# Hybrid three-branch attention layer with gated merge and convolutional feed-forward block

A Trainium2 kernel in Tile, and a series of changes to it. Each change is traced through the code, then its result is given.

The kernel normalizes 512 rows of `x`, runs memory, sliding-window and MoBA attention heads, merges the three branches through tanh gates, and finishes with an up-projection, a causal convolution, a gated GELU and a Strassen-style down-projection. Most weights stream through `issue`, which loads a "raw" tile by DMA and splits it into a high and a low float32r part; each such product is then three matmuls, as in `mm3`. The head projections from `x` and the merges are generators in `Filler`, stepped between the stages of each attention head so that PE has other matmuls to issue. PE keeps the code's order through `manual_schedule`, and the vector and scalar engines do so as well until `opening.close()`. All other order comes from tracked tile accesses and from pool slots, where a tile holds its slot until its last accessor is done.

## The inputs

The reference program's inputs, by name, type and shape:

~~~text
x: float32 [1, 512, 1024]
mem: float32 [1, 256, 1024]
norm_mix_pre: float32 [1, 1024]
norm_mix_post: float32 [1, 1024]
norm_ffn_pre: float32 [1, 1024]
norm_ffn_post: float32 [1, 1024]
norm_mem: float32 [1, 1024]
w_in: float32 [1, 1024, 5888]
rel_bias: float32 [32, 16]
swa_sinks: float32 [1, 8]
w_mem_kv: float32 [1, 1024, 1024]
w_branch_moba: float32 [1, 512, 1024]
w_branch_swa: float32 [1, 512, 1024]
w_branch_mem: float32 [1, 512, 1024]
w_out: float32 [1, 1024, 1024]
w_ffn_up: float32 [1, 1024, 5632]
ffn_conv_w: float32 [1, 3, 5632]
ffn_conv_b: float32 [1, 5632]
w_ffn_down: float32 [1, 2816, 1024]
~~~

## The kernel

This version passes the check below.

~~~python
import math
from contextlib import ExitStack
import numpy as np
import concourse.bass as bass
import concourse.tile as tile
from concourse import mybir
from concourse.masks import make_identity
from concourse._compat import with_exitstack
F32 = mybir.dt.float32
F32R = mybir.dt.float32r
AF = mybir.ActivationFunctionType
ALU = mybir.AluOpType
AX = mybir.AxisListType
PSUM = bass.MemoryType.PSUM
DRAM = bass.MemoryType.DRAM
P = 128
SEQ = 512
D = 1024
KD = D // P
TT = SEQ // P
MEM_LEN = 256
FH = 2816
NF = FH // P
EPS = 1e-6
BIG = 1e30
VLEN = 640
EARLY = 4
NG = 5
NS = 4 * NG
C_QMB, C_KMB, C_VMB, C_QSW, C_KSW, C_QME = 0, 512, 1024, 1536, 2048, 2304
C_GMB, C_GSW, C_GME = 2816, 3840, 4864
@with_exitstack
def tile_hybrid_layer(
    ctx: ExitStack,
    tc: tile.TileContext,
    x, mem, norm_mix_pre, norm_mix_post, norm_ffn_pre, norm_ffn_post, norm_mem,
    w_in, rel_bias, swa_sinks, w_mem_kv, w_branch_moba, w_branch_swa, w_branch_mem,
    w_out, w_ffn_up, ffn_conv_w, ffn_conv_b, w_ffn_down,
    onehot, maskrow, out,
):
    nc = tc.nc
    act, dve, pool, pe, sp = nc.scalar, nc.vector, nc.gpsimd, nc.tensor, nc.sync
    x2, mem2, out2 = x[0], mem[0], out[0]
    win, wkv = w_in[0], w_mem_kv[0]
    cp = ctx.enter_context(tc.tile_pool(name="cp", bufs=1))
    wp = ctx.enter_context(tc.tile_pool(name="wp", bufs=3))
    mp = ctx.enter_context(tc.tile_pool(name="mp", bufs=2))
    pp = ctx.enter_context(tc.tile_pool(name="pp", bufs=2, space=PSUM))
    dr = ctx.enter_context(tc.tile_pool(name="dr", bufs=1, space=DRAM))
    ctx.enter_context(tc.manual_schedule(engines={mybir.EngineType.PE}))
    ap_stack = ExitStack()
    ap = ap_stack.enter_context(tc.tile_pool(name="ap", bufs=2))
    count = [0]
    def T(pool_, shape, dt, tag, bufs=None):
        count[0] += 1
        kw = {} if bufs is None else {"bufs": bufs}
        return pool_.tile(shape, dt, tag=tag, name=f"{tag}_{count[0]}", **kw)
    def PT(tag):
        return T(pp, [P, 512], F32, tag, {"pj": 2, "s": 3, "t": 2, "o": 1}[tag])
    def ring():
        return T(ap, [P, 512], F32R, "r", 23)
    def oring():
        return T(ap, [P, 512], F32R, "oT", 16)
    def tiny(n):
        return T(cp, [P, n], F32, f"tiny{n}", 12)
    def split(hi, lo, src, scale=None, eng=dve):
        if scale is None:
            act.activation(hi, src, AF.Copy)
            eng.tensor_tensor(lo, src, hi.bitcast(F32), op=ALU.subtract)
        else:
            act.activation(hi, src, AF.Copy, scale=scale)
            dve.scalar_tensor_tensor(lo, src, scale, hi.bitcast(F32), op0=ALU.mult, op1=ALU.subtract)
    stream = []
    units = {}
    issued = [0]
    on_pool = set()
    raws = {}
    def fetch(i):
        src = stream[i][0]
        k = src.shape[0] // P
        raws[i] = T(wp, [P, 1024], F32, "raw", 4)
        sp.dma_start(raws[i][:].rearrange("p (k c) -> p k c", k=k), src.rearrange("(k p) c -> p k c", p=P))
    def issue(upto):
        while issued[0] <= min(upto, len(stream) - 1):
            i = issued[0]
            src, into = stream[i]
            k, c = src.shape[0] // P, src.shape[1]
            if i not in raws:
                fetch(i)
            view = raws.pop(i)[:].rearrange("p (k c) -> p k c", k=k)
            if into is None:
                dst = [(T(wp, [P, 1024], F32R, "whi", 3)[:], T(wp, [P, 1024], F32R, "wlo", 3)[:])]
            else:
                dst = into()
            hi, lo = [], []
            n = max(1, k // len(dst))
            for j, (a, b) in enumerate(dst):
                a3, b3 = (w.rearrange("p (k c) -> p k c", k=n) for w in (a, b))
                part = view[:, j * n : (j + 1) * n, :] if k > 1 else view[:, :, j * c // len(dst) : (j + 1) * c // len(dst)]
                split(a3, b3, part, eng=pool if i in on_pool else dve)
                hi += [a3[:, q, :] for q in range(n)]
                lo += [b3[:, q, :] for q in range(n)]
            units[i] = (hi, lo)
            issued[0] += 1
    def block(src, into=None):
        stream.append((src, into))
        return len(stream) - 1
    def unit(i, ahead=2):
        issue(i + ahead)
        return units[i]
    def mm3(ps, wh, wl, xh, xl, start, stop):
        pe.matmul(ps, wh, xh, start=start, stop=False)
        pe.matmul(ps, wh, xl, start=False, stop=False)
        pe.matmul(ps, wl, xh, start=False, stop=stop)
    def product(idx, c0, act_h, act_l, kc, evac, n=SEQ, every=2, ahead=2):
        u = unit(idx, ahead)
        ps = PT("pj")
        for k in range(kc):
            mm3(ps[:, 0:n], u[0][k][:, c0 : c0 + P], u[1][k][:, c0 : c0 + P], act_h(k), act_l(k), k == 0, k == kc - 1)
            if (k + 1) % every == 0:
                if k == kc - 1:
                    evac(ps)
                yield
    class Filler:
        def __init__(self):
            self.tasks = []
            self.at = 0
            self.gen = None
        def add(self, name, *args, **kw):
            self.tasks.append((name, lambda: product(*args, **kw)))
        def add_gen(self, name, make):
            self.tasks.append((name, make))
        def step(self, n):
            for _ in range(n):
                for p_ in pending:
                    p_[0] += 1
                while self.at < len(self.tasks):
                    if self.gen is None:
                        self.gen = self.tasks[self.at][1]()
                    try:
                        next(self.gen)
                        break
                    except StopIteration:
                        self.gen = None
                        self.at += 1
        def until(self, name):
            last = max(i for i, t in enumerate(self.tasks) if t[0] == name)
            while self.at <= last:
                self.step(1)
    fill = Filler()
    pending = []
    def later(f):
        pending.append([0, f])
    def flush(age=2):
        while pending and pending[0][0] >= age:
            pending.pop(0)[1]()
    col = lambda c: block(win[:, c : c + P])
    def merge_blocks(gcol, wb, c2):
        return [col(gcol + (2 * c2 + j) * P) for j in range(2)] + [block(wb[:, c2 * 256 : c2 * 256 + 256])]
    def moba_blocks(pr):
        return [col(c + pr * P) for c in (C_KMB, C_QMB, C_VMB)]
    b_mem = [block(wkv[k * 256 : (k + 1) * 256, c : c + 512]) for c in (0, 512) for k in range(4)]
    b_qme = [col(C_QME + h * P) for h in range(4)]
    b_ksw, b_vsw = col(C_KSW), col(C_KSW + P)
    b_qsw = [col(C_QSW + pr * P) for pr in range(4)]
    b_gme = [merge_blocks(C_GME, w_branch_mem[0], c2) for c2 in range(4)]
    b_mb = [moba_blocks(0)]
    b_gsw = []
    for pr in range(1, 4):
        b_mb.append(moba_blocks(pr))
        b_gsw.append(merge_blocks(C_GSW, w_branch_swa[0], pr - 1))
    b_gsw.append(merge_blocks(C_GSW, w_branch_swa[0], 3))
    b_gmb = [merge_blocks(C_GMB, w_branch_moba[0], c2) for c2 in range(4)]
    b_up = [None] * (2 * NF)
    def up_block(i, into=None):
        c = i // 2 + NF * (i % 2)
        b_up[i] = block(w_ffn_up[0][:, c * P : (c + 1) * P], into)
    b_out = []
    out_home = {3: ring, 4: oring, 5: oring, 6: oring, 7: oring}
    for k in range(KD):
        home = out_home.get(k)
        b_out.append(block(w_out[0][k * P : (k + 1) * P, :], home and (lambda home=home: [(home()[:], home()[:]) for _ in range(2)])))
    up_block(0, lambda: [tuple(T(mp, [P, 1280], F32R, "P", 2)[:, 0:1024] for _ in range(2))])
    up_block(1, lambda: [tuple(T(ap, [P, 512], F32R, "pt", 5)[:] for _ in range(2)) for _ in range(2)])
    for i in range(2, 2 * NF):
        up_block(i)
    on_pool.update([b_mem[3], b_mem[4]] + b_up[:3])
    ident = T(cp, [P, P], F32, "ident")
    make_identity(nc, ident)
    opening = ExitStack()
    opening.enter_context(tc.manual_schedule(engines={mybir.EngineType.DVE, mybir.EngineType.Activation}))
    mem_t = [[T(mp, [P, 512], F32, "mx", 8)[:] for _ in range(2)] for _ in range(2)]
    gains = T(mp, [P, 512], F32, "gt", 2)
    first = [T(wp, [P, 1024], dt, tag, n) for dt, tag, n in ((F32, "raw", 4), (F32R, "whi", 3), (F32R, "wlo", 3))]
    halves = [slice(0, 512), slice(512, 1024)]
    def mem_rows_in(eng, t, h):
        eng.dma_start(mem_t[t][h], mem2[t * P : (t + 1) * P, halves[h]])
    sp_first = lambda k: wkv[k * P : (k + 1) * P, 0:512]
    act.dma_start(gains[0:8, 0:P], norm_mem[0].rearrange("(k p) -> k p", p=P))
    for t in range(2):
        mem_rows_in(sp, t, 0)
    for k in range(2):
        sp.dma_start(first[0][:, halves[k]], sp_first(k))
    for t in range(2):
        mem_rows_in(sp, t, 1)
    for i in range(1, 4):
        fetch(i)
    for j, g in enumerate((norm_mix_pre, norm_ffn_pre)):
        sp.dma_start(gains[32 + 8 * j : 40 + 8 * j, 0:P], g[0].rearrange("(k p) -> k p", p=P))
    issued[0] = 1
    units[0] = tuple([w[:, c] for c in halves] for w in first[1:])
    warm = PT("s")
    def keep_warm(n):
        for _ in range(n):
            pe.transpose(warm[:, 0:P], ident[:], ident[:])
    keep_warm(19)
    mhalf = T(cp, [P, 4], F32, "mhalf")
    pool.memset(mhalf[:], -0.5)
    def root(ss, r=None):
        v, r = tiny(1), tiny(1) if r is None else r
        dve.scalar_tensor_tensor(v[:], ss[:, 0:1], EPS, ss[:, 1:2], op0=ALU.add, op1=ALU.add)
        pool.tensor_tensor(r[:], v[:], mhalf[:, 0:1], op=ALU.pow)
        return r
    def rstd(halves, r=None):
        ss = tiny(2)
        junk = [T(mp, [P, 512], F32, "o", 3) for _ in range(2)]
        act.activation(junk[0][:], halves[0], AF.Square, scale=1.0 / math.sqrt(D), accum_out=ss[:, 0:1])
        dve.scalar_tensor_tensor(junk[1][:], halves[1], 1.0 / D, halves[1], op0=ALU.mult, op1=ALU.mult, accum_out=ss[:, 1:2])
        return root(ss, r)
    def norm_rows(halves):
        r = rstd(halves)
        dve.tensor_scalar(halves[0], halves[0], r[:], None, op0=ALU.mult)
        act.activation(halves[1], halves[1], AF.Copy, scale=r[:])
    def transposed(rows, k, tag, hi, lo, gcol):
        ps = PT(tag)
        n = len(rows) * P
        for t, halves in enumerate(rows):
            pe.transpose(ps[:, t * P : (t + 1) * P], halves[k // 4][:, (k % 4) * P : (k % 4 + 1) * P], ident[:])
        split(hi, lo, ps[:, 0:n], gam[:, gcol + k : gcol + k + 1])
    psg = PT("t")
    pe.transpose(psg[:, 0:8], gains[0:8, 0:P], ident[0:8, 0:8])
    gam = T(cp, [P, 24], F32, "gam")
    dve.tensor_copy(gam[:, 0:8], psg[:, 0:8])
    crow = ffn_conv_w.rearrange("l t (c p) -> (l t c) p", p=P)
    brow = ffn_conv_b.rearrange("l (c p) -> (l c) p", p=P)
    memT = [oring() for _ in range(KD)]
    mem_h = lambda k: memT[k][:, 0:MEM_LEN]
    mem_l = lambda k: memT[k][:, MEM_LEN:SEQ]
    k_me, v_me = {}, []
    mem_sc = [T(cp, [P, 1], F32, f"mem_sc{t}") for t in range(2)]
    mem_r = T(mp, [P, 512], F32, "gt", 2)
    ones = mem_r[:, MEM_LEN : MEM_LEN + P]
    pool.memset(ones, 1.0)
    diags = []
    def mem_row_scale(t):
        diag = T(mp, [P, 512], F32, "op", 2)
        dve.tensor_scalar(diag[:, 0:P], ident[:], rstd(mem_t[t], mem_sc[t])[:], None, op0=ALU.mult)
        diags.append(diag)
    def mem_rows():
        ps = PT("o")
        for t in range(2):
            pe.matmul(ps[:, t * P : (t + 1) * P], ones, diags[t][:, 0:P], start=True, stop=True)
        dve.tensor_copy(mem_r[:, 0:MEM_LEN], ps[:, 0:MEM_LEN])
    def scaled(ps):
        vs = T(mp, [P, 512], F32, "o", 3)
        dve.tensor_tensor(vs[:, 0:MEM_LEN], ps[:, 0:MEM_LEN], mem_r[:, 0:MEM_LEN], op=ALU.mult)
        return vs
    def keep_k_me(h):
        def f(ps):
            vs = scaled(ps)
            kt = ring()
            split(kt[:, 0:MEM_LEN], kt[:, MEM_LEN:SEQ], vs[:, 0:MEM_LEN])
            k_me[h] = kt
        return f
    def values_mem():
        banks = [PT("t") for _ in range(2)]
        for k in range(KD):
            u = unit(b_mem[4 + k // 2], 2)
            for t in range(2):
                xh, xl = mem_h(k)[:, t * P : (t + 1) * P], mem_l(k)[:, t * P : (t + 1) * P]
                pe.matmul(banks[t][:], xh, u[0][k % 2], start=k == 0, stop=False)
                pe.matmul(banks[t][:], xh, u[1][k % 2], start=False, stop=False)
                pe.matmul(banks[t][:], xl, u[0][k % 2], start=False, stop=k == KD - 1)
            if k == KD - 1:
                for t in range(2):
                    vh, vl = ring(), ring()
                    split(vh[:], vl[:], banks[t][:], mem_sc[t][:])
                    v_me.append((vh, vl))
            yield
    mem_turn = lambda k: transposed(mem_t, k, "tto"[k % 3], mem_h(k), mem_l(k), 0)
    kbank = [PT(tg) for tg in ("s", "s", "pj", "pj")]
    def keys_mem(k):
        u = units[b_mem[k // 2]]
        for h in range(4):
            c = slice(h * P, (h + 1) * P)
            mm3(kbank[h][:, 0:MEM_LEN], u[0][k % 2][:, c], u[1][k % 2][:, c], mem_h(k), mem_l(k), k == 0, k == KD - 1)
    for k in range(4):
        mem_turn(k)
        if k < 2:
            split(*(w[:, halves[k]] for w in (first[1], first[2], first[0])))
        elif k == 2:
            issue(1)
    keep_warm(8)
    x_t = []
    for t in range(TT):
        if t < 2:
            x_t.append([T(mp, [P, 512], F32, "mx", 8)[:] for _ in range(2)])
        else:
            xt = T(mp, [P, 1280], F32, "P", 2)
            x_t.append([xt[:, 0:512], xt[:, 512:1024]])
        for h in range(2):
            sp.dma_start(x_t[t][h], x2[t * P : (t + 1) * P, h * 512 : (h + 1) * 512])
    for k in range(KD):
        if k == KD - 1:
            mem_rows()
        keys_mem(k)
        if k < 4:
            mem_turn(k + 4)
        if k in (1, 3):
            issue(k // 2 + 2)
        if k == 4:
            psg2 = PT("t")
            pe.transpose(psg2[:, 0:16], gains[32:48, 0:P], ident[32:48, 32:48])
            dve.tensor_copy(gam[:, 8:24], psg2[:, 0:16])
        if k in (3, 4):
            mem_row_scale(k - 3)
        if k in (5, 6):
            norm_rows(x_t[k - 5])
    issue(4)
    norm_rows(x_t[2])
    for h in range(2):
        keep_k_me(h)(kbank[h])
    issue(5)
    for h in range(2, 4):
        keep_k_me(h)(kbank[h])
    norm_rows(x_t[3])
    opening.close()
    fill.add_gen("vme", values_mem)
    fill.step(2)
    hTh = T(mp, [P, KD, SEQ], F32R, "hT", 2)
    hTl = T(mp, [P, KD, SEQ], F32R, "hT", 2)
    ra, rb_ = T(mp, [P, 512], F32, "op", 2), T(mp, [P, 512], F32, "gt", 2)
    sp.dma_start(ra[:, 0:P], crow[0:P, :])
    sp.dma_start(rb_[0:4, 0:P], crow[P:132, :])
    sp.dma_start(rb_[4:48, 0:P], brow)
    for k in range(KD):
        transposed(x_t, k, "s", hTh[:, k, :], hTl[:, k, :], 8)
        if k < KD - 2:
            fill.step(1)
    psc = PT("o")
    pe.transpose(psc[:, 0:P], ra[:, 0:P], ident[:])
    pe.transpose(psc[:, P:176], rb_[0:48, 0:P], ident[0:48, 0:48])
    convw = T(cp, [P, 176], F32, "convw")
    dve.tensor_copy(convw[:], psc[:, 0:176])
    h_h = lambda k: hTh[:, k, :]
    h_l = lambda k: hTl[:, k, :]
    oh = T(mp, [P, 1280], F32, "P", 2)
    sp.dma_start(oh[:, 0:VLEN], onehot)
    rb = T(mp, [P, 512], F32, "o", 3)
    pool.memset(rb[:, 0:P], 0.0)
    sp.dma_start(rb[0:32, 0:16], rel_bias)
    mrow = T(mp, [P, 1280], F32, "P", 2)
    sp.dma_start(mrow[0:16, 0:VLEN], maskrow)
    sink = T(cp, [P, 8], F32, "sink")
    nsink = T(cp, [P, 8], F32, "nsink")
    sp.dma_start(sink[:], bass.AP(tensor=swa_sinks.tensor, offset=swa_sinks.offset, ap=[[0, P], [1, 8]]))
    bvec = dr.tile([16, VLEN], F32, name="bvec")
    def bias_rows():
        for c0, c1 in ((0, 512), (512, VLEN)):
            ps = PT("t")
            pe.matmul(ps[:, 0 : c1 - c0], rb[:, 0:P], oh[:, c0:c1], start=True, stop=True)
            dve.scalar_tensor_tensor(mrow[0:16, c0:c1], ps[0:16, 0 : c1 - c0], -1.0, mrow[0:16, c0:c1], op0=ALU.mult, op1=ALU.add)
        sp.dma_start(bvec[:], mrow[0:16, 0:VLEN])
    bias_tiles = {}
    def bias_tile(head):
        n = 512 if head < 8 else 256
        tb = T(ap, [P, 512], F32, "tb", 2)
        sp.dma_start(tb[:, 0:n], bass.AP(tensor=bvec.tensor, offset=bvec.offset + head * VLEN, ap=[[1, P], [1, n]]))
        bias_tiles[head] = tb
    got = {}
    def q_pair(name):
        def f(ps):
            qa, qb = ring(), ring()
            for q, s, o in ((qa, 0, 64), (qb, 64, 0)):
                act.activation(q[s : s + 64], ps[s : s + 64], AF.Copy, scale=-0.125)
                dve.scalar_tensor_tensor(q[o : o + 64], ps[s : s + 64], -0.125, q[s : s + 64].bitcast(F32), op0=ALU.mult, op1=ALU.subtract)
            got[name] = (qa, qb)
        return f
    def k_pair(name):
        def f(ps):
            res = []
            pr_ = ps[:, ::-1]
            for s, o in ((0, 64), (64, 0)):
                kh, kl = ring(), ring()
                act.activation(kh[s : s + 64], pr_[s : s + 64], AF.Copy)
                dve.tensor_tensor(kl[s : s + 64], pr_[s : s + 64], kh[s : s + 64].bitcast(F32), op=ALU.subtract)
                act.activation(kh[o : o + 64], kh[s : s + 64].bitcast(F32), AF.Copy)
                dve.tensor_copy(kl[o : o + 64], kl[s : s + 64].bitcast(F32))
                res.append((kh, kl))
            got[name] = res
        return f
    def v_pair(name):
        def f(ps):
            vs = T(mp, [P, 512], F32, "o", 3)
            act.activation(vs[:], ps[:, ::-1], AF.Copy)
            def turn():
                pt = PT("s")
                for b in range(TT):
                    pe.transpose(pt[:, b * P : (b + 1) * P], vs[:, b * P : (b + 1) * P], ident[:])
                p3 = pt[:].rearrange("p (b c) -> p b c", b=TT)
                res = []
                for j in range(2):
                    v3 = ring()[:].rearrange("p (b c) -> p b c", b=TT)
                    split(v3[:, :, 0:64], v3[:, :, 64:128], p3[:, :, j * 64 : (j + 1) * 64])
                    res.append(v3)
                got[name] = res
            later(turn)
        return f
    def normalize(pt_, offs, sums):
        rc = tiny(4)
        dve.reciprocal(rc[:], sums[:])
        for i, (o, n) in enumerate(offs):
            dve.tensor_scalar(pt_[:, o : o + n], pt_[:, o : o + n], rc[:, i : i + 1], None, op0=ALU.mult)
    def transpose_out(blocks):
        n = len(blocks) * P
        ps = PT("t")
        for i, b in enumerate(blocks):
            pe.transpose(ps[:, i * P : (i + 1) * P], b, ident[:])
        hi = T(ap, [P, 512], F32R, "pt", 5)
        lo = T(ap, [P, 512], F32R, "pt", 5)
        split(hi[:, 0:n], lo[:, 0:n], ps[:, 0:n])
        return hi, lo
    def pv(po, v3, b, o0, pair, m0, n, first=False, last=False):
        pe.matmul(po[:, o0 : o0 + n], v3[:, 3 - b, :], pair[0][:, m0 : m0 + n], start=first, stop=False, skip_group_check=True)
        pe.matmul(po[:, o0 : o0 + n], v3[:, 3 - b, :], pair[1][:, m0 : m0 + n], start=False, stop=last, skip_group_check=True)
    def o_half(po, opair, s):
        tmp = T(mp, [P, 512], F32, "o", 3)
        act.activation(tmp[0:64], po[64:128], AF.Copy)
        dve.tensor_tensor(opair[s : s + 64], po[0:64], tmp[0:64], op=ALU.add)
    def o_split(src):
        oh_, ol_ = oring(), oring()
        split(oh_[:], ol_[:], src)
        return oh_, ol_
    def self_scores(q, kk, i, k0, n, tb, dst, limit, mn, sm):
        ps = PT("s")
        for j in range(2):
            pe.matmul(ps[:, 0:n], q[:, i * P : (i + 1) * P], kk[j][:, k0 : k0 + n], start=j == 0, stop=j == 1)
        dve.tensor_tensor_reduce(dst, ps[:, 0:n], tb[:, 0:n], 1.0, limit, ALU.add, ALU.min, mn[:, i : i + 1])
        act.activation(dst, dst, AF.Exp, bias=mn[:, i : i + 1], scale=-1.0, accum_out=sm[:, i : i + 1])
    def moba_head(head, q, kk, v3, opair, s0):
        offs = [(0, 128), (128, 256), (384, 384), (768, 512)]
        p_ = T(mp, [P, 1280], F32, "P", 2)
        mn, sm = tiny(4), tiny(4)
        blk = lambda i, b: p_[:, offs[i][0] + (i - b) * P : offs[i][0] + (i - b + 1) * P]
        def score(i):
            o, n = offs[i]
            self_scores(q, kk, i, 512 - n, n, bias_tiles[head], p_[:, o : o + n], 3e38, mn, sm)
        for i in (3, 2, 1):
            score(i)
        yield
        score(0)
        normalize(p_, offs, sm)
        yield
        t0 = transpose_out([blk(i, 0) for i in range(4)])
        t1 = transpose_out([blk(1, 1), blk(2, 1), blk(3, 1), blk(3, 3)])
        yield
        po = PT("o")
        pv(po, v3, 0, 0, t0, 0, 512, first=True)
        t2 = transpose_out([blk(2, 2), blk(3, 2)])
        pv(po, v3, 1, 128, t1, 0, 384)
        pv(po, v3, 3, 384, t1, 384, 128)
        yield
        pv(po, v3, 2, 256, t2, 0, 256, last=True)
        o_half(po, opair, s0)
        yield
    def swa_head(head, q, kk, v3, opair, s0):
        offs = [(0, 128), (128, 256), (384, 256), (640, 256)]
        p_ = T(mp, [P, 1280], F32, "P", 2)
        mn, sm, es = tiny(4), tiny(4), tiny(4)
        blk = lambda i, b: p_[:, offs[i][0] + (i - b) * P : offs[i][0] + (i - b + 1) * P]
        def score(i):
            o, n = offs[i]
            self_scores(q, kk, i, (3 - i) * P, n, bias_tiles[8 + head], p_[:, o : o + n], nsink[:, head : head + 1], mn, sm)
        for i in (3, 2, 1):
            score(i)
        yield
        score(0)
        act.activation(es[:], mn[:], AF.Exp, bias=sink[:, head : head + 1])
        dve.tensor_tensor(sm[:], sm[:], es[:], op=ALU.add)
        normalize(p_, offs, sm)
        yield
        t0 = transpose_out([blk(0, 0), blk(1, 0), blk(2, 2), blk(3, 2)])
        t1 = transpose_out([blk(1, 1), blk(2, 1), blk(3, 3)])
        yield
        po = PT("o")
        pv(po, v3, 0, 0, t0, 0, 256, first=True)
        pv(po, v3, 2, 256, t0, 256, 256)
        pv(po, v3, 1, 128, t1, 0, 256)
        pv(po, v3, 3, 384, t1, 256, 128, last=True)
        o_half(po, opair, s0)
        yield
    def mem_head(h, q, kt, out_):
        qh, ql = q
        p_ = T(mp, [P, 1280], F32, "P", 2)
        mn, sm = tiny(4), tiny(4)
        for g in range(2):
            ps = PT("s")
            for j in range(2):
                isl = slice((2 * g + j) * P, (2 * g + j + 1) * P)
                dst = ps[:, j * 256 : (j + 1) * 256]
                pe.matmul(dst, qh[:, isl], kt[:, 0:256], start=True, stop=False)
                pe.matmul(dst, qh[:, isl], kt[:, 256:512], start=False, stop=False)
                pe.matmul(dst, ql[:, isl], kt[:, 0:256], start=False, stop=True)
            dve.tensor_reduce(mn[:, 2 * g : 2 * g + 2], ps[:].rearrange("p (a b) -> p a b", a=2), axis=AX.X, op=ALU.min)
            for j in range(2):
                i = 2 * g + j
                act.activation(p_[:, i * 256 : (i + 1) * 256], ps[:, j * 256 : (j + 1) * 256], AF.Exp, bias=mn[:, i : i + 1], scale=-1.0, accum_out=sm[:, i : i + 1])
            yield
        normalize(p_, [(i * 256, 256) for i in range(4)], sm)
        pts = [transpose_out([p_[:, i * 256 + b * P : i * 256 + (b + 1) * P] for i in range(4)]) for b in range(2)]
        yield
        po = PT("o")
        for b in range(2):
            mm3(po[:], v_me[b][0][:, h * P : (h + 1) * P], v_me[b][1][:, h * P : (h + 1) * P], pts[b][0][:], pts[b][1][:], b == 0, b == 1)
        out_.append(o_split(po[:]))
        yield
    def drive(gen, steps):
        for n in steps:
            next(gen)
            fill.step(n)
            flush()
        assert next(gen, None) is None
    merged, mT, gates = [], [], {}
    def add_merge(branch, c2, blocks, oT):
        def gate(j):
            def f(ps):
                g = T(mp, [P, 512], F32, "gt", 2)
                act.activation(g[:], ps[:], AF.Tanh, scale=0.5)
                gates[j] = g
            return f
        def mix(j):
            def f(ps):
                g, c = gates[j], 2 * c2 + j
                if branch == 0:
                    m = T(mp, [P, 512], F32, "mx", 8)
                    merged.append(m)
                    dve.scalar_tensor_tensor(m[:], g[:], 1.0, ps[:], op0=ALU.add, op1=ALU.mult)
                else:
                    dve.scalar_tensor_tensor(g[:], g[:], 1.0, ps[:], op0=ALU.add, op1=ALU.mult)
                    pool.tensor_tensor(merged[c][:], merged[c][:], g[:], op=ALU.add)
                if branch == 2:
                    mh, ml = ring(), ring()
                    split(mh[:], ml[:], merged[c][:], 0.5)
                    mT.append((mh, ml))
            return f
        for j in range(2):
            fill.add(f"gate{branch}_{2 * c2 + j}", blocks[j], 0, h_h, h_l, KD, gate(j))
        for j in range(2):
            fill.add(f"mix{branch}_{2 * c2 + j}", blocks[2], j * P, lambda k: oT[k][0][:], lambda k: oT[k][1][:], 4, mix(j))
    o_me, o_sw, o_mb = [], [], []
    def q_mem(h):
        def f(ps):
            qh, ql = ring(), ring()
            split(qh[:], ql[:], ps[:], -1.0 / math.sqrt(128.0))
            got[f"qme{h}"] = (qh, ql)
        return f
    add = lambda name, idx, evac: fill.add(name, idx, 0, h_h, h_l, KD, evac)
    for h in range(4):
        add(f"qme{h}", b_qme[h], q_mem(h))
    add("ksw", b_ksw, k_pair("ksw"))
    add("vsw", b_vsw, v_pair("vsw"))
    for pr in range(4):
        add(f"qsw{pr}", b_qsw[pr], q_pair(f"qsw{pr}"))
    fill.until("qme0")
    flush(0)
    fill.until("qme1")
    bias_rows()
    for h in range(4):
        fill.until(f"qme{h}")
        drive(mem_head(h, got[f"qme{h}"], k_me[h], o_me), (2, 3, 2, 1))
    bias_tile(8)
    dve.tensor_scalar(nsink[:], sink[:], -1.0, None, op0=ALU.mult)
    for c2 in range(4):
        add_merge(0, c2, b_gme[c2], o_me)
    def add_moba(pr):
        for nm, idx, kind in zip("kqv", b_mb[pr], (k_pair, q_pair, v_pair)):
            add(f"{nm}mb{pr}", idx, kind(f"{nm}mb{pr}"))
    add_moba(0)
    for pr in range(4):
        fill.until(f"qsw{pr}")
        flush(0)
        opair = T(mp, [P, 512], F32, "op", 2)
        for j in range(2):
            h = 2 * pr + j
            bias_tile(8 + h + 1 if h < 7 else 0)
            drive(swa_head(h, got[f"qsw{pr}"][j], got["ksw"][h // 4], got["vsw"][h // 4], opair, 64 * j), (2, 3, 2, 0))
        o_sw.append(o_split(opair[:]))
    for pr in range(1, 4):
        add_moba(pr)
        add_merge(1, pr - 1, b_gsw[pr - 1], o_sw)
    add_merge(1, 3, b_gsw[3], o_sw)
    for c2 in range(4):
        add_merge(2, c2, b_gmb[c2], o_mb)
    for pr in range(4):
        fill.until(f"vmb{pr}")
        if len(pending):
            fill.step(2)
            flush(0)
            fill.step(1)
        opair = T(mp, [P, 512], F32, "op", 2)
        for j in range(2):
            h = 2 * pr + j
            if h < 7:
                bias_tile(h + 1)
            drive(moba_head(h, got[f"qmb{pr}"][j], got[f"kmb{pr}"][j], got[f"vmb{pr}"][j], opair, 64 * j), (2, 3, 2, 1, 0))
        o_mb.append(o_split(opair[:]))
    fill.until("mix2_7")
    gpost = [T(ap, [P, 512], F32, "tb", 2) for _ in range(2)]
    for h in range(2):
        sp.dma_start(gpost[h][:], bass.AP(tensor=norm_mix_post.tensor, offset=norm_mix_post.offset + h * 512, ap=[[0, P], [1, 512]]))
    x1 = {}
    h1l = T(mp, [P, KD, SEQ], F32R, "hT", 2)
    h1h = T(mp, [P, KD, SEQ], F32R, "hT", 2)
    def residual(t):
        x1[t] = [T(mp, [P, 512], F32, "mx", 8) for _ in range(2)]
        for h in range(2):
            sp.dma_start(x1[t][h][:], x2[t * P : (t + 1) * P, h * 512 : (h + 1) * 512])
    def post_norm(banks, gain):
        ss = tiny(2)
        ys = []
        for h in range(2):
            junk = T(mp, [P, 512], F32, "o", 3)
            act.activation(junk[:], banks[h], AF.Square, scale=1.0 / math.sqrt(D), accum_out=ss[:, h : h + 1])
            if h:
                r = root(ss)
            y = T(mp, [P, 512], F32, "gt" if h else "op", 2)
            dve.tensor_tensor(y[:], banks[h], gain[h][:], op=ALU.mult)
            ys.append(y)
        return r, ys
    def mix_norm(t, banks):
        r, ys = post_norm([b[:] for b in banks], gpost)
        for h in range(2):
            dve.scalar_tensor_tensor(x1[t][h][:], ys[h][:], r[:], x1[t][h][:], op0=ALU.mult, op1=ALU.add)
        r2 = rstd([a[:] for a in x1[t]])
        for h in range(2):
            dve.tensor_scalar(ys[h][:], x1[t][h][:], r2[:], None, op0=ALU.mult)
        return [y[:] for y in ys]
    def h1_turn(half, rows, k, tag):
        c = slice(half * 256, half * 256 + 256)
        transposed(rows, k, tag, h1h[:, k, c], h1l[:, k, c], 16)
    def out_block(banks, k, t):
        hs, ls = units[b_out[k]]
        a = slice(t * P, (t + 1) * P)
        mh, ml = mT[k]
        for h in range(2):
            wh, wl = (w[h] if len(w) == 2 else w[0][:, h * 512 : (h + 1) * 512] for w in (hs, ls))
            st, end = k == 0, k == KD - 1
            pe.matmul(banks[h][:], mh[:, a], wh, start=st, stop=False)
            pe.matmul(banks[h][:], mh[:, a], wl, start=False, stop=False)
            pe.matmul(banks[h][:], ml[:, a], wh, start=False, stop=end)
    rows = [[], []]
    banks = [[PT(tg) for tg in tags] for tags in ("ss", "tt")]
    for k in range(KD):
        issue(b_out[k] + 2)
        out_block(banks[0], k, 0)
        if k < KD - 2:
            out_block(banks[1], k, 1)
        if 2 <= k < 2 + TT:
            residual(k - 2)
    rows[0].append(mix_norm(0, banks[0]))
    for k in range(KD - 2, KD):
        out_block(banks[1], k, 1)
    rows[0].append(mix_norm(1, banks[1]))
    last = [[PT("pj"), PT("pj")], [PT(tg) for tg in "so"]]
    for t in range(2, TT):
        for k in range(KD):
            out_block(last[t - 2], k, t)
            if t == TT - 1:
                h1_turn(0, rows[0], k, "t")
        rows[1].append(mix_norm(t, last[t - 2]))
    turn1 = lambda k: h1_turn(1, rows[1], k, "totstoto"[k])
    early = {}
    for i in range(EARLY):
        ps = PT("s" if i < 2 else "pj")
        u = units[b_up[i]] if i < 2 else unit(b_up[i], 1)
        for k in range(KD):
            mm3(ps[:, 0:256], u[0][k], u[1][k], h1h[:, k, 0:256], h1l[:, k, 0:256], k == 0, k == KD - 1)
            if i == EARLY - 1 and k >= KD - 3:
                turn1(k - (KD - 3))
        early[i] = (ps, u)
    turn1(3)
    ap_stack.close()
    fp = ctx.enter_context(tc.tile_pool(name="fp", bufs=2))
    c_tile = lambda: T(fp, [P, 512], F32, "c", 4)
    c_next = [c_tile()]
    gpair = [T(fp, [P, 4, 2, 256], F32, "G", NG) for _ in range(NG)]
    gsum = [T(fp, [P, 3, 512], F32, "S", NG - 1)[:] for _ in range(NG - 1)]
    grest = T(fp, [P, NF - NS, SEQ], F32, "gN", 1)
    def quarters(d):
        return [[gpair[d][:, 2 * c + r].rearrange("p j c -> p (j c)") for r in range(2)] for c in range(2)]
    def sums(d):
        (a11, a12), (a21, a22) = quarters(d)
        s1, s2, s4 = (gsum[d][:, i, :] for i in range(3))
        pool.tensor_tensor(s1, a21, a22, op=ALU.subtract)
        pool.tensor_tensor(s2, s1, a11, op=ALU.subtract)
        pool.tensor_tensor(a21, a11, a21, op=ALU.subtract)
        pool.tensor_tensor(s4, a12, s2, op=ALU.add)
    def up_products(i):
        if i in early:
            ps, u = early[i]
            a = 256
        else:
            u = unit(b_up[i])
            ps = PT("t" if i < EARLY + 2 else "pj")
            a = 0
        for k in range(KD):
            mm3(ps[:, a:512], u[0][k], u[1][k], h1h[:, k, a:512], h1l[:, k, a:512], k == 0, k == KD - 1)
            yield ps
    def conv(i, ps):
        ch = i // 2 + NF * (i % 2)
        c = c_next.pop() if c_next else c_tile()
        act.activation(c[:], ps[:], AF.Identity, scale=convw[:, 88 + ch : 89 + ch], bias=convw[:, 132 + ch : 133 + ch])
        dve.scalar_tensor_tensor(c[:, 1:512], ps[:, 0:511], convw[:, 44 + ch : 45 + ch], c[:, 1:512], op0=ALU.mult, op1=ALU.add)
        dve.scalar_tensor_tensor(c[:, 2:512], ps[:, 0:510], convw[:, ch : ch + 1], c[:, 2:512], op0=ALU.mult, op1=ALU.add)
        return c
    for f in range(NF):
        if f == 0:
            for k, banks in enumerate(zip(up_products(0), up_products(1))):
                if k + 4 < KD:
                    turn1(k + 4)
            issue(b_up[EARLY + 1])
        else:
            banks = [list(up_products(2 * f))[-1]]
        cg = conv(2 * f, banks[0])
        act.activation(cg[:], cg[:], AF.Gelu_apprx_tanh)
        if f:
            banks.append(list(up_products(2 * f + 1))[-1])
            issue(b_up[min(2 * f + 3, 2 * NF - 1)])
        cv = conv(2 * f + 1, banks[1])
        if f < NS:
            halves2 = lambda ap: ap.rearrange("p (c n) -> p c n", c=2)
            pool.tensor_tensor(gpair[f // 4][:, f % 2 :: 2, f % 4 // 2, :], halves2(cg[:]), halves2(cv[:]), op=ALU.mult)
        else:
            pool.tensor_tensor(grest[:, f - NS, :], cg[:], cv[:], op=ALU.mult)
        if f < NS - 4 and f % 4 == 3:
            sums(f // 4)
    gffn = [T(fp, [P, 512], F32, "gffn", 2) for _ in range(2)]
    for h in range(2):
        sp.dma_start(gffn[h][:], bass.AP(tensor=norm_ffn_post.tensor, offset=norm_ffn_post.offset + h * 512, ap=[[0, P], [1, 512]]))
    wd = w_ffn_down[0]
    bank = {t: [PT(tg) for tg in tags] for t, tags in ((0, "st"), (1, "st"), (2, ("s", "pj")), (3, ("o", "pj")))}
    big = [T(mp, [P, KD * SEQ], F32, "hT", 2) for _ in range(2)]
    part = [b[:, q * 1024 : (q + 1) * 1024] for b in big for q in range(4)]
    raw2, last_chain = part[0:5], part[5]
    gsum.append(big[1][:, 2048 : 2048 + 1536].rearrange("p (a c) -> p a c", c=512))
    sums(NG - 1)
    keep = [T(mp, [P, 1280], F32, "P", 2) for _ in range(2)]
    s_ = [t[:, 0:512] for t in keep]
    z5 = [t[:, 512:1024] for t in keep]
    u2 = [c_tile()[:] for _ in range(2)]
    chain = {}
    def quarter(d, r, c):
        return wd[d * 512 : (d + 1) * 512, c * 512 : (c + 1) * 512].rearrange("(j r p) c -> r p j c", j=2, r=2)[r]
    two = lambda ap: ap.rearrange("p (j c) -> p j c", j=2)
    def add_in(tile_, d, r, c):
        pool.dma_start(two(tile_), quarter(d, r, c), accum_op=ALU.add)
    seq = [(n, d) for n in (1, 5, 6, 3, 7, 4) for d in range(NG)]
    seq += [(0, k) for k in range(NS, NF)] + [(2, d) for d in range(NG)]
    def fetch_down(i):
        n, d = seq[i]
        if n == 1:
            chain[d] = T(wp, [P, 1024], F32, "raw", 4)[:] if d < 4 else last_chain
            sp.dma_start(two(chain[d]), quarter(d, 0, 0))
        elif n == 3:
            act.dma_start(two(raw2[d]), quarter(d, 1, 1))
        elif n == 2:
            sp.dma_start(two(chain[d]), quarter(d, 1, 0))
        elif n == 0:
            sp.dma_start(raw2[d - NS], wd[d * P : (d + 1) * P, :])
    ready = {}
    fetched = [0]
    def prepare(i):
        while fetched[0] <= min(i + 3, len(seq) - 1):
            fetch_down(fetched[0])
            fetched[0] += 1
        n, d = seq[i]
        if n == 0:
            q = d - NS
            w = raw2[q]
            both = [T(fp, [P, 1536], F32R, "S", NG - 1) for _ in range(2)]
            wh, wl = (b[:, 0:1024] for b in both)
            xh, xl = (b[:, 1024:1536] for b in both)
            x = grest[:, q, :]
        else:
            w = raw2[d] if n in (3, 7) else chain[d]
            wh, wl = T(wp, [P, 1024], F32R, "whi", 3)[:], T(wp, [P, 1024], F32R, "wlo", 3)[:]
            xh, xl = T(fp, [P, 512], F32R, "xh", 3)[:], T(fp, [P, 512], F32R, "xl", 3)[:]
            (a11, a12), (a21, a22) = quarters(d)
            s1, s2, s4 = (gsum[d][:, q, :] for q in range(3))
            x = {1: a11, 2: a12, 3: s4, 4: a22, 5: s1, 6: s2, 7: a21}[n]
        split(wh, wl, w)
        split(xh, xl, x)
        if n in (1, 5):
            add_in(chain[d], d, *{1: (0, 1), 5: (1, 1)}[n])
        elif n == 3:
            add_in(raw2[d], d, 0, 1)
        elif n == 7:
            add_in(chain[d], d, 1, 0)
        ready[i] = (wh, wl, xh, xl)
    prepared = [0]
    def upto(i):
        while prepared[0] <= min(i, len(seq) - 1):
            prepare(prepared[0])
            prepared[0] += 1
    def down3(ps, xh, xl, wh, wl, st, end):
        pe.matmul(ps[:], xh, wh, start=st, stop=False, skip_group_check=True)
        pe.matmul(ps[:], xh, wl, start=False, stop=False, skip_group_check=True)
        pe.matmul(ps[:], xl, wh, start=False, stop=end, skip_group_check=True)
    def rest(t, h, end=True):
        c, a = slice(h * 512, (h + 1) * 512), slice(t * P, (t + 1) * P)
        for i in range(NG * 6, NG * 6 + NF - NS):
            wh, wl, xh, xl = ready[i]
            k = seq[i][1]
            down3(bank[t][h], xh[:, a], xl[:, a], wh[:, c], wl[:, c], k == NS and t > 1 and h == 1, end and k == NF - 1)
    sq = {t: tiny(2) for t in range(TT)}
    scaled_y = {}
    def finish(t, h, src):
        junk = T(mp, [P, 512], F32, "o", 3)
        act.activation(junk[:], src, AF.Square, scale=1.0 / math.sqrt(D), accum_out=sq[t][:, h : h + 1])
        y = T(mp, [P, 512], F32, "gt" if h else "op", 2)
        dve.tensor_tensor(y[:], src, gffn[h][:], op=ALU.mult)
        scaled_y[t, h] = y
    def put(t):
        r = root(sq[t])
        for h in range(2):
            y = scaled_y[t, h]
            dve.scalar_tensor_tensor(y[:], y[:], r[:], x1[t][h][:], op0=ALU.mult, op1=ALU.add)
            (sp if h else act).dma_start(out2[t * P : (t + 1) * P, h * 512 : (h + 1) * 512], y[:])
    into = {1: (0, 0), 2: (0, 0), 5: (0, 1), 3: (0, 1), 6: (2, 0), 7: (2, 0), 4: (2, 0)}
    for i, (n, d) in enumerate(seq):
        upto(i + 2)
        if n == 0:
            if d == NF - 1:
                for t in (2, 3):
                    for h in range(2):
                        rest(t, h)
                        part_ = z5[t - 2] if h else s_[t - 2]
                        dve.tensor_tensor(part_, part_, bank[t][h][:], op=ALU.add)
                        finish(t, h, part_)
                    put(t)
                for t in (0, 1):
                    rest(t, 1)
                    dve.tensor_tensor(u2[t], bank[t][1][:], u2[t], op=ALU.subtract)
                    finish(t, 1, u2[t])
            continue
        wh, wl, xh, xl = ready.pop(i)
        t0, h = into[n]
        last = n == 2 and d == NG - 1
        for j, p in ((0, 0), (1, 0), (0, 1), (1, 1)) if last else ((0, 0), (0, 1), (1, 0), (1, 1)):
            if last and p > j:
                rest(0, 0)
                finish(0, 0, bank[0][0][:])
                put(0)
            a, c = slice(j * 256 + p * P, j * 256 + (p + 1) * P), slice(j * 512, (j + 1) * 512)
            mid = n in (1, 5, 6, 7) and d == NG - 1 and j == 1
            down3(bank[t0 + p][h], xh[:, a], xl[:, a], wh[:, c], wl[:, c], n in (1, 5, 6) and d == 0 and j == 0, mid)
        if d == NG - 1:
            for p in range(2):
                if n == 1:
                    act.activation(s_[p], bank[p][0][:], AF.Copy)
                elif n == 5:
                    dve.tensor_tensor(z5[p], bank[p][1][:], s_[p], op=ALU.subtract)
                elif n == 6:
                    dve.tensor_tensor(u2[p], bank[2 + p][0][:], s_[p], op=ALU.add)
                elif n == 7:
                    dve.tensor_tensor(z5[p], z5[p], bank[2 + p][0][:], op=ALU.subtract)
    rest(1, 0)
    finish(1, 0, bank[1][0][:])
    put(1)
_INS = ["x", "mem", "norm_mix_pre", "norm_mix_post", "norm_ffn_pre", "norm_ffn_post", "norm_mem",
        "w_in", "rel_bias", "swa_sinks", "w_mem_kv", "w_branch_moba", "w_branch_swa", "w_branch_mem",
        "w_out", "w_ffn_up", "ffn_conv_w", "ffn_conv_b", "w_ffn_down"]
_OUTS = [((1, 512, 1024), "float32")]
def _shape_constants():
    c = np.arange(VLEN)
    dist = c - 127
    n = np.maximum(dist, 0)
    nf = np.maximum(n, 1).astype(np.float32)
    large = 16 + (np.log(nf / np.float32(16)) / np.float32(math.log(8.0)) * np.float32(16)).astype(np.int32)
    bucket = np.where(n < 16, n, np.minimum(large, 31))
    onehot = np.zeros((P, VLEN), np.float32)
    onehot[bucket, c] = 1.0
    mask = np.zeros((16, VLEN), np.float32)
    mask[:, dist < 0] = BIG
    mask[8:, dist >= 128] = BIG
    return {"onehot": onehot, "maskrow": mask}
def kernel(**inputs):
    import concourse.bacc as _bacc
    from concourse.bass_utils import run_bass_kernel_spmd as _run
    nc = _bacc.Bacc("TRN2", target_bir_lowering=False, num_devices=1)
    arrays, args = {}, []
    given = {n: np.ascontiguousarray(inputs[n]) for n in _INS}
    given.update(_shape_constants())
    for name, a in given.items():
        arrays[f"in_{name}_dram"] = a
        args.append(nc.dram_tensor(f"in_{name}_dram", a.shape, mybir.dt.from_np(a.dtype), kind="ExternalInput").ap())
    for i, (shape, dtype) in enumerate(_OUTS):
        args.append(nc.dram_tensor(f"out_{i}_dram", shape, mybir.dt.from_np(np.dtype(dtype)), kind="ExternalOutput").ap())
    with tile.TileContext(nc, schedule_with_timeline_sim=True) as tc:
        tile_hybrid_layer(tc, *args)
    r = _run(nc, [arrays], core_ids=[0])
    return r.results[0]["out_0_dram"]
~~~

## The check

Each version is built for the chip and then run in the instruction-level simulator with its race detector on. The run must end, and the outputs must be finite and agree with the reference within bounds. A version can fail by a data race (a PSUM bank conflict among them), a semaphore race, a deadlock, NaN or inf, wrong values, a read of memory that it has not written, or a refusal by the build. The simulator fills memory that was never written with NaN and refuses most reads of bytes that still belong to an earlier tile. Tile gives a tile its slot at its first write; tiles of one tag take their slots in the order in which the code first writes them, while other ready work may be reordered; a deadlock over slots is found when the kernel is built.

## Change 1, to the kernel above

~~~diff
--- before.py
+++ after.py
@@ -209,7 +209,7 @@
         sp.dma_start(gains[32 + 8 * j : 40 + 8 * j, 0:P], g[0].rearrange("(k p) -> k p", p=P))
     issued[0] = 1
     units[0] = tuple([w[:, c] for c in halves] for w in first[1:])
-    warm = PT("s")
+    warm = PT("o")
     def keep_warm(n):
         for _ in range(n):
             pe.transpose(warm[:, 0:P], ident[:], ident[:])
~~~

The change gives the `warm` tile, which `keep_warm` fills with transposes of `ident`, the PSUM tag "o" with one slot in place of "s" with three. Two things are to be checked: whether the last write to `warm` precedes, in PE order, the first write of the next "o" tile, taken in `mem_turn`, and whether the "s" tiles of `kbank` still get their slots in order.

`keep_warm(19)` stands directly after `warm` is made, and `keep_warm(8)` stands after the loop that calls `mem_turn(k)` for k = 0 to 3. Both write `warm[:, 0:P]`. `mem_turn` takes its tag from `"tto"[k % 3]`: k = 0 and 1 take "t", and k = 2 takes "o", for which `PT` gives one slot. PE is under `manual_schedule`, so its order is nineteen transposes into `warm`, the one into `psg`, the turns 0 to 3, then eight more transposes into `warm`.

The last write to `warm` therefore follows the next "o" tile. The first `pe.transpose` of `mem_turn(2)` needs the only "o" slot. `warm` keeps that slot until its last accessor, in `keep_warm(8)`, has run. That accessor is behind `mem_turn(2)` on PE and cannot pass it. The circle is closed with one slot and two tiles.

The "s" tag has three slots, and `kbank` asks for two, so slots are not short there. Its matmuls in `keys_mem` stand behind the blocked transpose and are never reached.

Verdict: it deadlocks.

Result: the version deadlocked.

~~~text
DeadlockException: Deadlock detected!
Tile o_34_160 (needed by I-161, InstMatmult from kernel.py::238) is waiting for a slot of tag 'o' of pool 'pp' (bufs=1); all of that tag's slots are held by o_13_104.
Tile gt_106_447 (needed by I-449, InstDMACopy from kernel.py::344) is waiting for a slot of tag 'gt' of pool 'mp' (bufs=2); all of that tag's slots are held by gt_27_140, gt_6_85.
Tile P_130_574 (needed by I-575, InstDMACopy from kernel.py::358) is waiting for a slot of tag 'P' of pool 'mp' (bufs=2); all of that tag's slots are held by P_42_190, P_43_193.
Tile raw_86_396 (needed by I-397, InstDMACopy from kernel.py::82) is waiting for a slot of tag 'raw' of pool 'wp' (bufs=4); all of that tag's slots are held by raw_10_96, raw_11_98, raw_12_100, raw_74_369.
[cut]
~~~

## Change 2, to the kernel above

~~~diff
--- before.py
+++ after.py
@@ -85,9 +85,9 @@
             i = issued[0]
             src, into = stream[i]
             k, c = src.shape[0] // P, src.shape[1]
-            if i not in raws:
-                fetch(i)
-            view = raws.pop(i)[:].rearrange("p (k c) -> p k c", k=k)
+            raw = T(wp, [P, 1024], F32, "raw", 4)
+            view = raw[:].rearrange("p (k c) -> p k c", k=k)
+            sp.dma_start(view, src.rearrange("(k p) c -> p k c", p=P))
             if into is None:
                 dst = [(T(wp, [P, 1024], F32R, "whi", 3)[:], T(wp, [P, 1024], F32R, "wlo", 3)[:])]
             else:
~~~

The change makes `issue` allocate a "raw" tile and load it for every block, instead of taking the tile that `fetch` left in `raws`. Two things are to be checked: whether the opening's tiles in `raws`, now without a reader, release their "raw" slots to the later tiles, and whether each `split` in `issue` reads a `view` that its own DMA filled with the right block.

The opening fills all four "raw" slots: `first[0]` by two DMAs and one tile each for `fetch(1)`, `fetch(2)` and `fetch(3)`. No line now pops `raws`, so each of those three tiles has a single accessor, its own load. A release depends on accessors, and a dictionary entry is none, so the slot is free once that load has completed. `first[0]` is read by the splits at k = 0 and 1, which precede `issue(1)` at k = 2. The fifth "raw" tile thus waits only on work that the code places before it. Each later "raw" tile of `issue` is read only by its own `split` calls, which precede the next block's allocation.

In `issue`, `src` is `stream[i][0]` with `i = issued[0]`, and the DMA writes `view` of the same `raw` that `part` slices. A 256 by 512 block has k = 2, and a 1024 by 128 column has k = 8; either fills 1024 columns. The tracked write orders the split behind the DMA. Blocks 1 to 3 are loaded twice from an input that no line writes, so their values are unchanged.

Verdict: it passes the check.

Result: the version passed the check.

## Change 3, to the kernel above

~~~diff
--- before.py
+++ after.py
@@ -238,9 +238,9 @@
             pe.transpose(ps[:, t * P : (t + 1) * P], halves[k // 4][:, (k % 4) * P : (k % 4 + 1) * P], ident[:])
         split(hi, lo, ps[:, 0:n], gam[:, gcol + k : gcol + k + 1])
     psg = PT("t")
-    pe.transpose(psg[:, 0:8], gains[0:8, 0:P], ident[0:8, 0:8])
+    pe.transpose(psg[:, 0:24], gains[0:24, 0:P], ident[0:24, 0:24])
     gam = T(cp, [P, 24], F32, "gam")
-    dve.tensor_copy(gam[:, 0:8], psg[:, 0:8])
+    dve.tensor_copy(gam[:], psg[:, 0:24])
     crow = ffn_conv_w.rearrange("l t (c p) -> (l t c) p", p=P)
     brow = ffn_conv_b.rearrange("l (c p) -> (l c) p", p=P)
     memT = [oring() for _ in range(KD)]
@@ -259,7 +259,9 @@
     def mem_rows():
         ps = PT("o")
         for t in range(2):
-            pe.matmul(ps[:, t * P : (t + 1) * P], ones, diags[t][:, 0:P], start=True, stop=True)
+            diag = T(mp, [P, 512], F32, "op", 2)
+            dve.tensor_scalar(diag[:, 0:P], ident[:], rstd(mem_t[t], mem_sc[t])[:], None, op0=ALU.mult)
+            pe.matmul(ps[:, t * P : (t + 1) * P], ones, diag[:, 0:P], start=True, stop=True)
         dve.tensor_copy(mem_r[:, 0:MEM_LEN], ps[:, 0:MEM_LEN])
     def scaled(ps):
         vs = T(mp, [P, 512], F32, "o", 3)
~~~

The change widens the first gain transpose and the copy into `gam` to 24 columns, and makes `mem_rows` build its own `diag` tiles instead of reading `diags`. Two things are to be checked: whether every row of `gains[0:24, 0:P]` is written before the transpose into `psg` reads it, and whether the "op" slots filled in `mem_row_scale` are free when `mem_rows` writes its `diag` tiles.

Three DMAs write `gains`: one from `act` into rows 0:8, and two from the loop over `norm_mix_pre` and `norm_ffn_pre` into rows 32:40 and 40:48. No line writes rows 8:24. `gains` is the first tile of tag "gt" in `mp`, so no earlier tile left data in its slot, and the simulator's fill there is NaN.

The widened transpose makes row j of `gains` column j of `psg`. Columns 8 to 23 receive 16 * 128 = 2048 NaN elements out of 24 * 128 = 3072, two thirds of the region that the copy into `gam` takes. The version breaks at `psg`. In those columns only the check's rule is broken: `dve.tensor_copy(gam[:, 8:24], psg2[:, 0:16])` replaces them before `transposed` uses `gcol` 8 or 16, so a chip's result would not be harmed by them.

The "op" slots hold. `mem_row_scale` writes two tiles at k = 3 and 4, and nothing reads `diags` any more, so each is released after its `dve.tensor_scalar`. `mem_rows` writes its own pair at k = 7.

Verdict: it produces NaN or inf.

Result: the version produced NaN or inf.

~~~text
NonfiniteError: t_15_126 has 2048 nan elements, 66.66666666666666%
~~~

## Change 4, to the kernel above

~~~diff
--- before.py
+++ after.py
@@ -159,7 +159,8 @@
         return [col(gcol + (2 * c2 + j) * P) for j in range(2)] + [block(wb[:, c2 * 256 : c2 * 256 + 256])]
     def moba_blocks(pr):
         return [col(c + pr * P) for c in (C_KMB, C_QMB, C_VMB)]
-    b_mem = [block(wkv[k * 256 : (k + 1) * 256, c : c + 512]) for c in (0, 512) for k in range(4)]
+    b_mem = [block(wkv[:, c * P : (c + 1) * P]) for c in range(4)]
+    b_mem += [block(wkv[k * 256 : (k + 1) * 256, 512:1024]) for k in range(4)]
     b_qme = [col(C_QME + h * P) for h in range(4)]
     b_ksw, b_vsw = col(C_KSW), col(C_KSW + P)
     b_qsw = [col(C_QSW + pr * P) for pr in range(4)]
~~~

The change makes the first four entries of `b_mem` blocks of 128 columns over all rows of `wkv`, in place of 256 rows by 512 columns. Two things are to be checked: whether the hand-made `units[0]`, loaded through `sp_first`, holds the panels that its consumers take from it, and whether `keys_mem` finds in `units[b_mem[k // 2]]` the rows and columns that its indices name.

`units[0]` is built from `first[1:]` by `halves`, giving two panels of 128 by 512 for each part. `sp_first(k)` loads `wkv[k * P : (k + 1) * P, 0:512]` and does not use `b_mem`. `keys_mem(0)` and `keys_mem(1)` take `units[b_mem[0]]`, and their slices `c` end at 4 * 128 = 512. The first place holds for these two calls.

`keys_mem(2)` takes `units[b_mem[1]]`, which `issue(1)` built from a 1024 by 128 block. There k = 8 and c = 128; `dst` has one entry, so n = 8, and `hi` and `lo` each hold eight panels of 128 by 128. For h = 0 the slice is 0:128 and fits. For h = 1 it is 128:256, which lies outside a panel of 128 columns, so the build refuses the indexing in the `mm3` call of `keys_mem`.

A second fault lies behind it: panel 0 of that block holds rows 0 to 127, whereas k = 2 names rows 256 to 383. The range is met first, because slicing happens while the kernel is being traced, before any value exists.

Verdict: the build refuses it.

Result: the version was refused by the build.

~~~text
IndexError: slice (Some(128), Some(256), None) for dimension 1 is out of range [0, 128] for [128, 128]
  line 911, in kernel: tile_hybrid_layer(tc, *args)
  line 317, in tile_hybrid_layer: keys_mem(k)
  line 297, in keys_mem: mm3(kbank[h][:, 0:MEM_LEN], u[0][k % 2][:, c], u[1][k % 2][:, c], mem_h(k), mem_l(k), k == 0, k == KD - 1)
~~~

## Change 5, to the kernel above

~~~diff
--- before.py
+++ after.py
@@ -259,7 +259,9 @@
     def mem_rows():
         ps = PT("o")
         for t in range(2):
-            pe.matmul(ps[:, t * P : (t + 1) * P], ones, diags[t][:, 0:P], start=True, stop=True)
+            diag = T(mp, [P, 512], F32, "op", 2)
+            dve.tensor_scalar(diag[:, 0:P], ident[:], rstd(mem_t[t], mem_sc[t])[:], None, op0=ALU.mult)
+            pe.matmul(ps[:, t * P : (t + 1) * P], ones, diag[:, 0:P], start=True, stop=True)
         dve.tensor_copy(mem_r[:, 0:MEM_LEN], ps[:, 0:MEM_LEN])
     def scaled(ps):
         vs = T(mp, [P, 512], F32, "o", 3)
~~~

The change makes `mem_rows` call `rstd` and build a `diag` tile for each row block itself, while `mem_row_scale` still fills `diags`. Two things are to be checked: whether `mem_t` still holds the unscaled rows when the second `rstd` reads it and rewrites `mem_sc`, and whether the two "op" slots behind `diags` are released before `mem_rows` first writes its `diag` tiles.

`mem_t` is written only by the DMAs in `mem_rows_in`. `norm_rows`, which scales in place, is called with `x_t` alone, and `rstd` puts its squares into `junk`. The "mx" tag has 8 slots: four for `mem_t`, four for `x_t[0]` and `x_t[1]`. The ninth "mx" tile is `m` in `mix`, made after `opening.close()`. So the second `rstd`, at k = 7, reads the same rows and gives `mem_sc` the same value. The tracked rewrite follows the read in `mem_row_scale` and precedes `values_mem`. The opening now uses 2 + 4 + 2 + 4 = 12 "tiny1" tiles, and the tag has 12 slots.

`mem_row_scale` writes two "op" tiles at k = 3 and 4. Nothing reads `diags` now, so `dve.tensor_scalar` is the sole accessor of each, and both slots are released after it. The vector engine keeps code order here, so those writes precede the third and fourth "op" tiles in `mem_rows`. Ahead of these stand the norms of `x_t[0]` and `x_t[1]`, whose loads already have slots, so the matmuls with `ones` wait on nothing behind them.

Verdict: it passes the check.

Result: the version passed the check.
